# A change to a kernel

A Trainium2 kernel in raw Bass. Each change is traced through the code before it is run; then its result is given, and at the end why.

## The inputs

From the reference program:

~~~python
D_MODEL = 1024
BATCH = 1
SEQ = 1024
DEPTH = 1
CHUNK = 64
N_MEM = 256
RMS_EPS = 1e-6
ATT_HEADS = 16
ATT_KV_HEADS = 2
ATT_HEAD_DIM = 64
ATT_GROUP = ATT_HEADS // ATT_KV_HEADS
ATT_DIM = ATT_HEADS * ATT_HEAD_DIM
KV_DIM = ATT_KV_HEADS * ATT_HEAD_DIM
ATT_WINDOW = 128
WIN_CHUNKS = ATT_WINDOW // CHUNK
BAND = WIN_CHUNKS * CHUNK
NEG_INF = -1e30
RWKV_HEAD = 64
RWKV_HEADS = D_MODEL // RWKV_HEAD
RWKV_DIM = RWKV_HEADS * RWKV_HEAD
LORA_W = 64
LORA_A = 64
LORA_G = 128
RWKV_SHIFT_SIZES = (RWKV_DIM, RWKV_DIM, RWKV_DIM, LORA_W, LORA_A, LORA_G)
RWKV_SHIFT_DIM = 3 * RWKV_DIM + LORA_W + LORA_A + LORA_G
GN_EPS = 64e-5
IN_SIZES = (ATT_DIM, KV_DIM, KV_DIM, RWKV_SHIFT_DIM, D_MODEL, D_MODEL)
D_IN = ATT_DIM + 2 * KV_DIM + RWKV_SHIFT_DIM + 2 * D_MODEL
X_HEADS = 4
X_HEAD_DIM = D_MODEL // X_HEADS
D_FF = 2816
kernel_name = 'hybrid_swa_sinks_rwkv7_macaron_block'
~~~

The reference program's inputs, by name, type and shape:

~~~text
x: float32 [1, 1024, 1024]
mem: float32 [1, 256, 1024]
ffn1_norm: float32 [1, 1024]
ffn1_w_gate: float32 [1, 1024, 2816]
ffn1_w_up: float32 [1, 1024, 2816]
ffn1_w_down: float32 [1, 2816, 1024]
mix_norm: float32 [1, 1024]
w_in: float32 [1, 1024, 6656]
attn_sinks: float32 [1, 16]
rwkv_mu: float32 [1, 3328]
rwkv_w0: float32 [1, 1024]
rwkv_w2: float32 [1, 64, 1024]
rwkv_a0: float32 [1, 1024]
rwkv_a2: float32 [1, 64, 1024]
rwkv_g2: float32 [1, 128, 1024]
rwkv_k_k: float32 [1, 1024]
rwkv_k_a: float32 [1, 1024]
rwkv_r_k: float32 [1, 16, 64]
rwkv_ln_w: float32 [1, 1024]
rwkv_ln_b: float32 [1, 1024]
w_out: float32 [1, 1024, 1024]
cross_norm: float32 [1, 1024]
mem_norm: float32 [1, 1024]
w_cq: float32 [1, 1024, 1024]
w_ckv: float32 [1, 1024, 2048]
w_co: float32 [1, 1024, 1024]
ffn2_norm: float32 [1, 1024]
ffn2_w_gate: float32 [1, 1024, 2816]
ffn2_w_up: float32 [1, 1024, 2816]
ffn2_w_down: float32 [1, 2816, 1024]
final_norm: float32 [1024]
~~~

## The kernel

This version passes the check below. Parts that the changes do not touch are left out, as marked.

~~~python
import concourse.bass as bass
from concourse import mybir
from contextlib import ExitStack
import numpy as np
F32 = mybir.dt.float32
F32R = mybir.dt.float32r
ACT = mybir.ActivationFunctionType
ALU = mybir.AluOpType
AX = mybir.AxisListType
# ... lines 10 to 16 stand in the diff
HALF = 512
NF = 2816 // P
CH = 64
NC = HALF // CH
PAIRS = 8
NMEM = 256
MT = NMEM // P
# ... lines 24 to 26 left out
LEVELS = [2, 4, 8, 16, 32]
# ... lines 28 to 32 left out
        "gb": 5632}
def constants():
    row, col = np.arange(P)[:, None], np.arange(P)[None, :]
    i, j = row % CH, np.arange(CH)[None, :]
# ... lines 37 to 43 stand in the diff
    parts["join1"] = joins(1, i, j)
    parts["base_upto"] = np.concatenate([joins(1, j, i), i <= j], 1)
# ... lines 46 to 52 stand in the diff
        at += a.shape[1]
    return np.concatenate([np.asarray(a, np.float32) for a in parts.values()], 1), where
def build(nc, d, out, x_spill, m_spill, h_spill, a_spill):
    table, where = constants()
    ctx = ExitStack()
    with ctx:
        def sem(name):
            return ctx.enter_context(nc.semaphore(name))
        BASE = BASE_WORDS
        arena = ctx.enter_context(nc.sbuf_tensor("arena", [P, BASE], F32))
        opened = []
        work = [None]
        bank = ctx.enter_context(nc.psum_tensor("bank", [P, 8, 512], F32))
# ... lines 66 to 92 left out
        def open_work(scope):
            work[0] = scope.enter_context(nc.sbuf_tensor(f"work{len(opened)}", [P, SBUF_WORDS - BASE], F32))
            opened.append(1)
        def c(name):
            at, n = where[name]
            return cst[:, at:at + n]
# ... lines 99 to 138 left out
        class Norm:
# ... lines 140 to 204 left out
            def dve(self, dve, squared_before=False, ready=None):
# ... lines 206 to 209 left out
                V.tensor_scalar(sums_in[:, 0:nb], bank[:, 6, 0:2 * nb].rearrange("p (a b) -> p a b", b=2), 1.0 / D,
                                RMS_EPS, ALU.mult, ALU.add).then_inc(self.averaged, 1)
# ... lines 212 to 216 left out
                for kt in range(KT):
# ... lines 218 to 221 left out
                    V.scalar_tensor_tensor(out=self.sq[kt % 2] if self.parts else self.dst[:, kt],
                                           in0=self.src[:, kt], scalar=gain(self.name, kt), in1=factor,
                                           op0=ALU.mult, op1=ALU.mult).then_inc(self.done, 1)
# ... lines 225 to 238 left out
        def ffn(done, w_gate, w_up, w_down, norm_name):
# ... lines 240 to 244 left out
            def sem(name):
                own.append(scope.enter_context(nc.semaphore(f"{name}{done}")))
                return own[-1]
            def two_parts(name, *dims):
                return [scope.enter_context(nc.sbuf_tensor(f"{name}_{part}{done}", [P, *dims], F32R))
                        for part in ("high", "low")]
            work[0] = scope.enter_context(nc.sbuf_tensor(f"ffn_work{done}", [P, raw_words + 2 * T // 2 + post_words],
# ... lines 252 to 278 left out
            def flat(t):
                return t.rearrange("p a b -> p (a b)")
# ... lines 281 to 303 left out
            with nc.Block() as block:
                @block.sync
                def _(sp):
# ... lines 307 to 319 left out
                    for i in range(4):
                        sp.dma_start(x_spill[:, 2 * i * T:2 * (i + 1) * T], flat(xT[:, 2 * i:2 * i + 2])).then_inc(
# ... lines 322 to 324 left out
                    for g in range(GROUPS):
# ... lines 326 to 330 left out
                        elif g + 2 == GROUPS:
# ... lines 332 to 334 left out
                            sp.dma_start(flat(xT), x_spill[:, :]).then_inc(s_back, 16)
# ... lines 336 to 421 left out
                def _(act):
                    A = nc.scalar.activation
# ... lines 424 to 450 left out
                    def round_input(k):
                        for kt in range(KT // 2):
# ... lines 453 to 458 left out
                            A(h[0][:, k, kt], input_at[k][:, kt], ACT.Copy).then_inc(s_bhigh, 1)
                    def copy(g, m, e):
# ... lines 461 to 463 left out
                        A(post[2 * m + e], bank[:, A_BANK[e], :], ACT.Copy).then_inc(s_copied, 1)
                    def silu(g, m):
# ... lines 466 to 472 left out
                        A(dst, src, ACT.Silu).then_inc(s_silu, 1)
# ... lines 474 to 518 left out
                def _(dve):
# ... lines 520 to 548 left out
                    def add(g, m):
                        first, bk, k = {0: (0, C_BANK, 1), 1: (4, B_BANK, 3), 2: (2, B_BANK, 6)}[m]
                        for e in range(2):
                            dve.wait_ge(s_prod, products_done(PRODUCTS * g + k, e))
                            dve.wait_ge(s_copied, 6 * g + {0: 0, 1: 4, 2: 2}[m] + e + 1)
                            V.tensor_tensor(post[first + e], bank[:, bk[e], :], post[first + e],
                                            ALU.add).then_inc(s_added, 1)
# ... lines 556 to 609 left out
                    def add_down(n):
                        if n == 0:
                            dve.wait_ge(s_back, 16)
                        for o in range(KT):
                            xs = xT[:, o, n * HALF:(n + 1) * HALF]
                            dve.wait_ge(s_down, KT * n + o + 1)
                            V.scalar_tensor_tensor(out=xs, in0=bank[:, BANK_OF[o], :], scalar=0.5, in1=xs,
                                                   op0=ALU.mult, op1=ALU.add).then_inc(s_out, 1)
# ... lines 618 to 657 left out
        def shared():
# ... lines 659 to 675 left out
            with nc.Block() as block:
# ... lines 677 to 737 left out
                def _(act):
                    def round_panel(j):
# ... lines 740 to 742 left out
                        nc.scalar.activation(pw[0][:, j % 2], panel[j % 3], ACT.Copy).then_inc(s_phigh, 1)
# ... lines 744 to 748 left out
                    for j in range(5):
# ... lines 750 to 753 left out
                        nc.scalar.activation(dst[j], bank[:, b:b + 2, :].rearrange("p a b -> p (a b)"),
                                             ACT.Copy).then_inc(s_stored, 1)
# ... lines 756 to 760 left out
                def _(dve):
                    nrm.dve(dve)
                    dve.wait_ge(s_pad, 3)
                    for j, dst in enumerate([uT, ugT]):
                        dve.wait_ge(s_stored, 4 + j)
                        nc.vector.tensor_sub(diff[:], raw[:, j, 0:T], raw[:, j, 1:T + 1]).then_inc(s_mix, 1)
                        dve.wait_ge(s_mix, 2 * j + 1)
                        nc.vector.scalar_tensor_tensor(out=dst[:], in0=diff[:], scalar=par_u[:, j:j + 1],
                                                       in1=raw[:, j, 1:T + 1], op0=ALU.mult,
                                                       op1=ALU.add).then_inc(s_mix, 1)
# ... lines 771 to 777 left out
                    nc.vector.tensor_scalar(ugT[:], ugT[:], 0.5, 0.5, ALU.mult, ALU.add).then_inc(s_u, 1)
# ... lines 779 to 781 left out
        def mixer():
            own = ExitStack()
            a = Space(xT.rearrange("p a b -> p (a b)"))
            a2 = Space(own.enter_context(nc.sbuf_tensor("mix_work", [P, free_words], F32)))
            ITER = 2 * PAIRS
# ... lines 787 to 790 left out
            prob, prob_t = a(NC, P), a(NC, P)
            base, before = ([a(NC, P) for _ in range(2)] for _ in range(2))
            assert a.at == KT * T
            scaled = a2(NC, 2, CH)
            g_out, oa, bonus = ([a2(HALF) for _ in range(2)] for _ in range(3))
            ar = [a2(NC, 3, CH) for _ in range(2)]
            zraw, zsave = a2(3, HALF + 1), a2(3, PAIRS)
            q_t, ga_t, gb_t = a2(HALF), a2(HALF), a2(HALF)
            lora = a2(2, P)
            km, rm, vm, kp = a2(HALF), a2(HALF), a2(HALF), a2(HALF)
            mixed = [km, rm, vm]
            ld, cum, pin = a2(HALF), a2(HALF), a2(HALF)
            kk, av, t1, t2, g_raw = a2(HALF), a2(HALF), a2(HALF), a2(HALF), a2(HALF)
            b_tok, k_tok, v_tok = ([a2(NC, CH) for _ in range(2)] for _ in range(3))
            state = a2(PAIRS, 2, CH)
            p1, sa = a2(CH), a2(CH)
            y_sb, yc, ysq = a2(HALF), a2(HALF), a2(HALF)
# ... lines 808 to 814 stand in the diff
            b_ch, k_ch = scaled[:, :, 0, :], scaled[:, :, 1, :]
            xt = [t[:, :, 0:CH] for t in base]
            def by_chunk(t):
                return t.rearrange("p (a b) -> p a b", a=NC)
# ... lines 819 to 825 stand in the diff
                if name not in sems:
                    sems[name] = own.enter_context(nc.semaphore(name))
                return sems[name]
            def hs(t, e):
                return t[e * CH:(e + 1) * CH]
            def over_chunks(m, n=NC):
                return m.unsqueeze(1).broadcast_to([m.shape[0], n, m.shape[1]])
            def two(bk):
                return bank[:, bk:bk + 2, :].rearrange("p a (c b) -> p (a c) b", b=P)
            def one(bk):
                return bank[:, bk, :].rearrange("p (c b) -> p c b", b=CH)
            def four(bk):
# ... lines 838 to 846 stand in the diff
            s_raw = [sem(f"mix_panel_loaded{j}") for j in range(2)]
            s_lora = sem("lora_panels_loaded")
            s_zero = sem("mix_zeroed")
            s_half = [sem(f"second_half_loaded{kt}") for kt in range(KT)]
# ... lines 851 to 853 left out
            def col(unit):
                return COLS[PROJ[unit % NP]] + (unit // NP % PAIRS) * P
            with nc.Block() as block:
                @block.sync
                def _(sp):
# ... lines 859 to 865 left out
                    def load_lora(i):
# ... lines 867 to 870 left out
                        sp.dma_start(lora[CH:P, 0, :], d["a2"][:, at:at + P]).then_inc(s_lora, 16)
                        sp.dma_start(lora[:, 1, :], d["g2"][:, at:at + P]).then_inc(s_lora, 16)
                    def write_merged(b):
                        sp.wait_ge(S("merged_ready"), b + 1)
                        at = b % PAIRS * T + b // PAIRS * HALF
                        sp.dma_start(m_spill[:, at:at + HALF], mrg[b % 2][:]).then_inc(s_mw[b % 2], 16)
                    def load_second_half():
                        sp.wait_ge(S("proj_ready"), NP * PAIRS)
                        for kt in range(KT):
                            for w in range(2):
                                sp.dma_start(hA[w][:, kt].bitcast(F32),
                                             h_spill[w, :, kt * HALF:(kt + 1) * HALF]).then_inc(s_half[kt], 16)
# ... lines 883 to 897 left out
                    for j in range(2):
                        sp.wait_ge(s_mw[j], 16 * PAIRS)
                @block.gpsimd
                def _(pool):
                    G = nc.gpsimd
# ... lines 903 to 910 left out
                    def prepare(i):
                        p, live, out = i % PAIRS, i < ITER, i > 1
                        if live:
                            pool.wait_ge(S("proj_stored"), NP * i + 3)
                            if i < PAIRS:
                                G.tensor_copy(zsave[:, :, p:p + 1], zraw[:, :, HALF:HALF + 1]).then_inc(
                                    S("edge_copied"), 1)
                            else:
                                G.tensor_copy(zraw[:, :, 0:1], zsave[:, :, p:p + 1]).then_inc(S("edge_copied"), 1)
# ... lines 920 to 924 left out
                            for j in range(3):
                                G.tensor_tensor(mixed[j][:], zraw[:, j, 0:HALF], zraw[:, j, 1:1 + HALF],
                                                ALU.subtract).then_inc(S("diff_ready"), 1)
                            pool.wait_ge(S("cum_ready"), i + 1)
                            G.tensor_tensor(pex[:], cum[:], ld[:], ALU.subtract).then_inc(
                                S("cum_before_ready"), 1)
                        next_panel(i, 0)
                        if live:
                            pool.wait_ge(S("kk_sums_stored"), i + 1)
                            G.tensor_tensor(root[:], root_in[:], minus_half[:], ALU.pow).then_inc(
                                S("kk_rooted"), 1)
                            pool.wait_ge(S("den_ready"), i + 1)
                            G.tensor_tensor(prob[:], prob[:], den.unsqueeze(2).broadcast_to([P, NC, P]),
                                            ALU.mult).then_inc(S("probs_ready"), 1)
                        next_panel(i, 1)
# ... lines 940 to 946 stand in the diff
                            pool.wait_ge(S("var_stored"), i - 1)
                            G.tensor_tensor(root[:], root_in[:], minus_half[:], ALU.pow).then_inc(
                                S("var_rooted"), 1)
# ... lines 950 to 952 left out
                    def solve(i):
                        pool.wait_ge(S("x_copied"), i + 1)
                        G.tensor_tensor(x_st[:], x_st[:], over_chunks(c("join1")), ALU.mult).then_inc(
                            S("x_joined"), 1)
# ... lines 957 to 962 stand in the diff
                    for unit in range(NP + 2):
                        subtract_panel(unit)
                    for i in range(ITER + 2):
                        prepare(i)
                        if i < ITER:
                            solve(i)
                @block.tensor
                def _(pe):
                    mm = nc.tensor.matmul
                    def heads(out, lhs, rhs, start=True, stop=True):
                        for e in range(2):
                            last = mm(hs(out, e), hs(lhs, e), hs(rhs, e), start=start, stop=stop)
                        return last
# ... lines 976 to 988 left out
                    def prepare(i):
                        live, out, more = i < ITER, i > 1, i + 1 < ITER
# ... lines 991 to 993 left out
                        def seen(name, k=1, j=1):
                            pe.wait_ge(S(name), i * k + j)
# ... lines 996 to 1007 left out
                        if more:
                            if i > 0:
                                pe.wait_ge(S("xt_added"), 10 * i)
                            project(first)
                        if out:
                            seen_out("y_stored")
                            seen_out("state_ready", NC, NC)
                            mm(bank[:, C, :], c("centre"), y_sb[:], start=True, stop=True).then_inc(
# ... lines 1016 to 1067 left out
                    def solve(i):
                        b, live, back = i - 1, i < ITER, 0 < i <= ITER
                        pb = b % PAIRS
                        cur, old = ar[i % 2], ar[b % 2]
                        base_old, before_old, xt_old = base[b % 2], before[b % 2], xt[b % 2]
                        b_old, k_old, v_old = b_tok[b % 2], k_tok[b % 2], v_tok[b % 2]
                        xt_new = xt[i % 2]
                        def seen(name, k=1, j=1):
                            pe.wait_ge(S(name), i * k + j)
                        def seen_back(name, k=1, j=1):
                            pe.wait_ge(S(name), b * k + j)
# ... lines 1079 to 1086 left out
                        def by_heads(bk, lhs, rhs, chunks):
                            for m, n in enumerate(chunks):
                                last = heads(one(bk)[:, m, :], lhs(n), rhs(n))
                            return last
                        def to_other(out, lhs, rhs):
                            for e in range(2):
                                last = mm(hs(out, 1 - e), hs(lhs, e), hs(rhs, e), start=True, stop=True)
                            return last
                        def score_slot(s):
                            every = range(NC)
                            if s == 0:
                                seen("rows_ready", 4, 4)
                                seen("oa_ready")
                                for n in every:
                                    heads(one(F0)[:, n, :], cur[:, n, 0, :], b_ch[:, n, :])
                                    last = to_other(one(F3)[:, n, :], cur[:, n, 0, :], b_ch[:, n, :])
                                last.then_inc(S("n_ready"), 1)
                            elif s == 1:
                                scores(F1, b_ch, 0).then_inc(S("b_scores_ready"), 1)
                            elif s == 2:
# ... lines 1107 to 1113 stand in the diff
                                         every).then_inc(S("b_tok_ready"), 1)
                            elif s == 4:
                                seen("x_copied")
                                scores(F3, k_ch, 0).then_inc(S("k_scores_ready"), 1)
                            elif s == 5:
# ... lines 1119 to 1124 stand in the diff
                                seen("base_stored", 2, 1)
                                by_heads(F1, lambda n: k_ch[:, n, :], lambda n: cur[:, n, 2, :],
                                         every).then_inc(S("k_tok_ready"), 1)
                        def level_slot(n, k, beside=None):
                            q = k % 2
                            chunks = range(4 * q, 4 * q + 4)
                            if k < 2:
                                if n == 0:
                                    seen("xt0_ready", 2, q + 1)
                                    if q == 0:
                                        seen("base_stored", 2, 2)
# ... lines 1136 to 1144 stand in the diff
                                        chain_step(*beside, m - 1)
                            else:
                                seen("z_stored", 10, 2 * n + 1 + q)
                                if n == 0:
                                    seen("x0_ready")
                                    if q == 0:
                                        seen("before_stored", 2, 2)
                                        seen("v_tok_stored")
                                    else:
                                        seen("b_tok_stored")
                                        seen("k_tok_stored")
                                else:
                                    seen("x_added", 8, 2 * n - 1 + q)
                                for m, at in enumerate(chunks):
                                    grown = to_other(one(TB[q])[:, m, :], x_st[:, at, :], z_st[:, at, :])
                                    if m == 3:
                                        grown.then_inc(S("xt_grown"), 1)
                                    if n < 4:
                                        last = heads(one(XB[q])[:, m, :], z_st[:, at, :], x_st[:, at, :])
                                if n < 4:
                                    last.then_inc(S("x_grown"), 1)
                        def outputs(n, part=None):
                            y = one(Y)[:, n, :]
                            if part in (None, 0):
                                heads(y, v_old[:, n, :], before_old[:, n, CH:P], stop=False)
                            if part in (None, 1):
                                heads(y, state[:, pb, n % 2, :], old[:, n, 1, :], start=False, stop=False)
                                heads(y, sa, base_old[:, n, CH:P], start=False).then_inc(S("y_ready"), 1)
                        def chain_step(n, k, part=None):
                            if k == 0:
                                if part in (None, 0):
                                    seen_back("state_ready", NC, n)
                                    heads(bank[:, C, 0:CH], before_old[:, n, 0:CH], v_old[:, n, :], stop=False)
                                    heads(bank[:, C, 0:CH], old[:, n, 0, :], state[:, pb, n % 2, :],
                                          start=False).then_inc(S("p1_ready"), 1)
                                if n > 0 and part != 0:
                                    outputs(n - 1, part and part - 1)
                            elif k == 1:
# ... lines 1183 to 1202 stand in the diff
                                level_slot(*quarter(s), beside=step)
                                continue
                            elif live:
                                level_slot(*quarter(s))
                            if step:
                                chain_step(*step)
                        if back:
                            outputs(NC - 1)
# ... lines 1211 to 1213 left out
                    for i in range(ITER + 2):
                        prepare(i)
                        if i <= ITER:
                            solve(i)
                @block.scalar
                def _(act):
                    A = nc.scalar.activation
                    def round_panel(unit):
                        if unit < UNITS:
# ... lines 1223 to 1225 left out
                            A(pw[0][:, unit % 2], raw[unit % 2], ACT.Copy).then_inc(S("panel_high"), 1)
# ... lines 1227 to 1243 left out
                    def prepare(i):
                        live, out = i < ITER, i > 1
                        p = i % PAIRS
                        def seen(name, k=1, j=1):
                            act.wait_ge(S(name), i * k + j)
# ... lines 1249 to 1254 left out
                        if out:
                            seen_out("y_ready", NC, NC)
                            A(y_sb[:], bank[:, Y, :], ACT.Copy).then_inc(S("y_stored"), 1)
                        if live:
# ... lines 1259 to 1264 left out
                            A(ld[:], ld[:], ACT.Copy, bias=C_DECAY, scale=C_DECAY).then_inc(S("ld_ready"), 1)
                            seen("mixed", 3, 1)
                            A(t1[:], km[:], ACT.Square, scale=par_of("k_k", p)).then_inc(S("kk_squared"), 1)
                            A(kk[:], km[:], ACT.Copy, scale=par_of("k_k", p)).then_inc(S("kk_unscaled"), 1)
                            seen("att_shifted")
                            A(flat(prob), flat(prob), ACT.Exp).then_inc(S("att_exp_done"), 1)
                            A(es[:], mx[:], ACT.Exp, bias=par_of("sink", p), scale=-1.0).then_inc(
                                S("att_exp_done"), 1)
                            seen("cum_ready")
                            A(pin[:], cum[:], ACT.Exp).then_inc(S("decay_ready"), 1)
                        next_unit(0)
                        if live:
                            seen("cum_before_ready")
                            A(pinv[:], cum[:], ACT.Exp, scale=-1.0).then_inc(S("decay_ready"), 1)
                            A(pex[:], pex[:], ACT.Exp).then_inc(S("exclusive_ready"), 1)
                        if out:
                            seen_out("centred")
                            A(ysq[:], bank[:, C, :], ACT.Square).then_inc(S("yc_squared"), 1)
                            A(yc[:], bank[:, C, :], ACT.Copy).then_inc(S("yc_stored"), 1)
                        if live:
                            seen("lora_ready", 2, 2)
                            A(g_raw[:], bank[:, F0, :], ACT.Copy, scale=0.5).then_inc(S("g_stored"), 1)
                        next_unit(1)
                        next_unit(2)
                        if live:
                            seen("probs_transposed")
                            A(flat(prob_t), flat(bank[:, F2:F2 + 2, :]), ACT.Copy, scale=0.5).then_inc(
                                S("prob_t_stored"), 1)
                        next_unit(3)
                        if live:
                            seen("bonus_used")
                            A(bonus[i % 2][:], bonus[i % 2][:], ACT.Identity, bias=par_of("ln_b", p),
                              scale=1.0).then_inc(S("bonus_ready_ln"), 1)
                        next_unit(4)
# ... lines 1299 to 1304 stand in the diff
                            act.wait_ge(S(name), b * NC + n + 1)
# ... lines 1306 to 1311 stand in the diff
                                A(flat(b_tok[i % 2]), bank[:, P1, :], ACT.Copy).then_inc(S("b_tok_stored"), 1)
                            elif live and s == 6:
                                seen("v_tok_ready")
                                A(flat(v_tok[i % 2]), bank[:, F0, :], ACT.Copy).then_inc(S("v_tok_stored"), 1)
# ... lines 1316 to 1329 stand in the diff
                    round_panel(1)
                    for unit in range(NP):
                        store(unit)
                        round_panel(unit + 2)
                    for i in range(ITER + 2):
                        prepare(i)
                        if i <= ITER:
                            solve(i)
                @block.vector
                def _(dve):
# ... lines 1340 to 1345 left out
                    def after(step):
                        dve.wait_ge(S("dve_step"), step)
                    def prepare(i):
                        live, out = i < ITER, i > 1
                        p, b2 = i % PAIRS, i - 2
                        cur = ar[i % 2]
                        def seen(name, k=1, j=1):
                            dve.wait_ge(S(name), i * k + j)
                        def seen_out(name, k=1, j=1):
                            dve.wait_ge(S(name), b2 * k + j)
                        def mix(j, mu):
                            seen("diff_ready", 3, j + 1)
                            V.scalar_tensor_tensor(out=mixed[j][:], in0=mixed[j][:], scalar=par_of(mu, p),
                                                   in1=zraw[:, j, 1:1 + HALF], op0=ALU.mult,
                                                   op1=ALU.add).then_inc(S("mixed"), 1)
                        def store_var():
                            seen_out("var_ready")
                            V.tensor_scalar(root_in[:], bank[:, Y, 0:8].rearrange("p (a b) -> p a b", a=4),
                                            1.0 / CH, GN_EPS, ALU.mult, ALU.add).then_inc(S("var_stored"), 1)
                        if live:
# ... lines 1366 to 1382 left out
                            V.tensor_tensor_scan(cum[:], c("keep"), ld[:], 0.0, ALU.mult,
                                                 ALU.add).then_inc(S("cum_ready"), 1)
# ... lines 1385 to 1403 left out
                            V.tensor_tensor(k_ch, by_chunk(kp), by_chunk(pinv), ALU.mult).then_inc(
                                S("rows_ready"), 1)
                            seen("kk_rooted")
                            V.tensor_copy(spread, root[:].unsqueeze(3).broadcast_to([P, 4, 2, CH])).then_inc(
                                S("kk_spread"), 1)
                            V.tensor_tensor(cur[:, :, 1, :], by_chunk(rm), by_chunk(pin), ALU.mult).then_inc(
                                S("rows_ready"), 1)
                            V.scalar_tensor_tensor(out=t1[:], in0=rm[:], scalar=par_of("r_k", p), in1=kp[:],
                                                   op0=ALU.mult, op1=ALU.mult).then_inc(S("rk_ready"), 1)
# ... lines 1413 to 1421 left out
                            V.scalar_tensor_tensor(out=cur[:, :, 0, :], in0=by_chunk(kk), scalar=-1.0,
                                                   in1=by_chunk(pex), op0=ALU.mult, op1=ALU.mult).then_inc(
                                                       S("rows_ready"), 1)
                            after(made)
                            V.scalar_tensor_tensor(out=b_ch, in0=by_chunk(t2), scalar=0.5, in1=by_chunk(pinv),
                                                   op0=ALU.mult, op1=ALU.mult).then_inc(S("rows_ready"), 1)
                        if out:
# ... lines 1429 to 1431 left out
                            V.tensor_copy(spread, root[:].unsqueeze(3).broadcast_to([P, 4, 2, CH])).then_inc(
                                S("var_spread"), 1)
                        if out:
                            pb = b2 % PAIRS
# ... lines 1436 to 1440 left out
                            made = mark(V.scalar_tensor_tensor(out=yc[:], in0=yc[:], scalar=par_of("ln_w", pb),
                                                               in1=bonus[b2 % 2][:], op0=ALU.mult, op1=ALU.add))
# ... lines 1443 to 1448 left out
                        if live:
# ... lines 1450 to 1452 left out
                            V.scalar_tensor_tensor(out=oa[i % 2][:], in0=ga_t[:], scalar=1.0, in1=bank[:, F0, :],
                                                   op0=ALU.add, op1=ALU.mult).then_inc(S("oa_ready"), 1)
                            dve.wait_ge(S("proj_stored"), NP * i + 6)
                            seen("g_stored")
                            V.scalar_tensor_tensor(out=g_out[i % 2][:], in0=gb_t[:], scalar=1.0, in1=g_raw[:],
                                                   op0=ALU.add, op1=ALU.mult).then_inc(S("g_gated"), 1)
                            seen("bonus_ready")
                            V.tensor_tensor(bonus[i % 2][:], bank[:, F2, :], vm[:], ALU.mult).then_inc(
                                S("bonus_used"), 1)
                    def solve(i):
                        b, live, back = i - 1, i < ITER, 0 < i <= ITER
                        pb = b % PAIRS
                        base_new, before_new, xt_new = base[i % 2], before[i % 2], xt[i % 2]
                        def seen(name, k=1, j=1):
                            dve.wait_ge(S(name), i * k + j)
                        def seen_back(name, k=1, j=1):
                            dve.wait_ge(S(name), b * k + j)
                        def part(t, q):
                            return t[:, 4 * q:4 * q + 4]
                        def store_base(q):
                            seen("b_scores_ready", 2, q + 1)
                            V.tensor_tensor(part(base_new, q), four((F1, F2)[q]), over_chunks(c("base_upto"), 4),
                                            ALU.mult).then_inc(S("base_stored"), 1)
                            seen("base_stored", 2, q + 1)
                            V.tensor_tensor(part(xt_new, q), part(xt_new, q), over_chunks(c("stack_ident"), 4),
                                            ALU.add).then_inc(S("xt0_ready"), 1)
                        def store_before(q):
# ... lines 1480 to 1526 stand in the diff
                    V.memset(state[:], 0.0).then_inc(s_zero, 1)
                    dve.wait_ge(s_zero, 3)
                    dve.wait_ge(S("halves_ready"), 3)
                    for i in range(ITER + 2):
                        prepare(i)
                        if i <= ITER:
# ... lines 1533 to 1581 left out
        def cross():
# ... lines 1583 to 1585 left out
            work[0] = scope.enter_context(nc.sbuf_tensor("cross_work", [P, f32_words], F32))
            def two_parts(name, *dims):
                return [scope.enter_context(nc.sbuf_tensor(f"{name}_{part}", [P, *dims], F32R))
# ... lines 1589 to 1602 left out
            prob, prob_t = rc(8, NMEM), rc(MT, T)
# ... lines 1604 to 1614 left out
            def flat(t):
                return t.rearrange("p a b -> p (a b)")
            def load(sp, slot, view):
                sp.dma_start(raw[slot][:], view).then_inc(s_pan[slot], 16)
            def round_high(act, slot, k, pair):
# ... lines 1620 to 1622 left out
                nc.scalar.activation(pw[0][:, slot], raw[slot][:], ACT.Copy).then_inc(s_whigh, 1)
# ... lines 1624 to 1627 left out
            def round_source(act, n, kt):
                nc.scalar.activation(src[0][:, kt], oT[:, kt], ACT.Copy).then_inc(s_shigh, 1)
# ... lines 1630 to 1635 left out
            with nc.Block() as block:
                @block.sync
                def _(sp):
# ... lines 1639 to 1643 left out
                    for j in range(2):
                        load(sp, j, w_out[:, :, j * P:(j + 1) * P])
                        sp.dma_start(flat(oT[:, 4 * j:4 * j + 4, :]),
                                     m_spill[:, 4 * j * T:4 * (j + 1) * T]).then_inc(s_merged[j], 16)
# ... lines 1648 to 1650 left out
                    sp.dma_start(flat(xT), x_spill[:, :]).then_inc(s_x, 16)
# ... lines 1652 to 1685 left out
                def _(act):
# ... lines 1687 to 1689 left out
                    for j in range(16):
# ... lines 1691 to 1698 left out
                        if j < 8:
                            nc.scalar.activation(kT[:, j, :], src_bank, ACT.Copy).then_inc(s_kvs, 1)
                        else:
                            nc.scalar.activation(v_all[:, :, (j - 8) * P:(j - 7) * P],
                                                 src_bank.rearrange("p (a b) -> p a b", b=P),
                                                 ACT.Copy).then_inc(s_kvs, 1)
                @block.vector
                def _(dve):
                    for g in range(4):
                        dve.wait_ge(s_tr, g + 1)
                        nc.vector.tensor_copy(flat(memT[:, 2 * g:2 * g + 2, :]), bank[:, g, :]).then_inc(s_ev, 1)
                    nm.dve(dve)
                    nm.wait(dve)
            def project(done, w):
                k0 = 16 * done
                with nc.Block() as block:
# ... lines 1715 to 1756 left out
                    def _(dve):
                        if not done:
                            dve.wait_ge(s_x, 16)
                        for o in range(KT):
                            dve.wait_ge(s_ready, k0 + o + 1)
                            nc.vector.tensor_tensor(xT[:, o, :], flat(bank[:, 2 * (o % 4):2 * (o % 4) + 2, :]),
                                                    xT[:, o, :], ALU.add).then_inc(s_padd, 1)
# ... lines 1764 to 1774 left out
            with nc.Block() as block:
# ... lines 1776 to 1843 left out
                def _(act):
                    A = nc.scalar.activation
                    def store_q(i, t):
                        act.wait_ge(s_ready, i * 2 + (KT + t + 1))
                        A(qh[:, t, :], flat(bank[:, 4 + 2 * t:6 + 2 * t, :]), ACT.Copy).then_inc(s_qs, 1)
                    def head(i, last_head):
                        A(vh[:], v_all[:, :, ds(i * NMEM, NMEM)], ACT.Copy).then_inc(s_vs, 1)
                        act.wait_ge(s_sh, i + 1)
                        A(flat(prob), flat(prob), ACT.Exp, scale=1.0 / 16).then_inc(s_exp, 1)
# ... lines 1853 to 1861 left out
                        for m in range(MT):
                            act.wait_ge(s_pt, i * 2 + (m + 1))
                            A(prob_t[:, m, :], flat(bank[:, 2 * m:2 * m + 2, :]), ACT.Copy).then_inc(s_pts, 1)
# ... lines 1865 to 1875 left out
                def _(dve):
# ... lines 1877 to 1879 left out
                    with dve.Fori(0, XH) as i:
                        step = [0]
# ... lines 1882 to 1939 left out
~~~

## The check

Each version is built for the chip and then run in the instruction-level simulator with its race detector on. The run must end, and the outputs must be finite and agree with the reference within bounds. A version can fail by a data race, a semaphore race, a deadlock, NaN or inf, wrong values, a read of memory that it has not written, or a refusal by the build. The simulator fills memory that was never written with NaN and refuses most reads of bytes that still belong to an earlier tile.

## Change 1, to the kernel above

~~~diff
--- before.py
+++ after.py
@@ -10,7 +10,7 @@
 ds = bass.ds
 P = 128
 SBUF_WORDS = 53200
-BASE_WORDS = 10180
+BASE_WORDS = 10116
 D = 1024
 KT = D // P
 T = 1024
@@ -37,7 +37,6 @@
     parts = {"ident": row == col, "stack_ident": i == j, "bd_ones": row // CH == col // CH,
              "ones": np.ones((P, 2)), "dist": np.abs(i + CH - col),
              "neg_slope": -2.0 ** (-8.0 * (2 * np.arange(PAIRS)[None, :] + row // CH + 1) / 16),
-             "col_before_row": j < i,
              "keep": np.ones((P, 1)) * (np.arange(HALF)[None, :] % CH != 0)}
     def joins(m, a, b):
         return (a // (2 * m) == b // (2 * m)) & ((a // m) % 2 == 1) & ((b // m) % 2 == 0)
@@ -46,7 +45,7 @@
     parts["before_upto"] = np.concatenate([i < j, i <= j], 1)
     parts["centre"] = (row == col) - (row // CH == col // CH) / CH
     for m in LEVELS:
-        parts[f"join{m}T"] = joins(m, j, i)
+        parts[f"join{m}"] = joins(m, i, j)
     where, at = {}, 0
     for name, a in parts.items():
         where[name] = (at, a.shape[1])
@@ -808,7 +807,6 @@
             mrg = [a2(HALF) for _ in range(2)]
             alibi = a2(P)
             mx, es, den = a2(NC), a2(NC), a2(NC)
-            pend = [a2(NC) for _ in range(2)]
             root_in, root, minus_half = a2(4, 2), a2(4, 2), a2(4, 2)
             half = a2(3, PAIRS)
             spread = a2(4, 2, CH)
@@ -819,7 +817,8 @@
             def flat(t):
                 return t.rearrange("p a b -> p (a b)")
             work = flat(prob)
-            n_st, z_st, x_st = by_chunk(work[:, 0:HALF]), by_chunk(work[:, HALF:T]), by_chunk(flat(prob_t)[:, 0:HALF])
+            x_st, z_st = by_chunk(flat(prob_t)[:, 0:HALF]), by_chunk(work[:, HALF:T])
+            n_st, n_raw = [by_chunk(work[:, 0:HALF]), by_chunk(flat(prob_t)[:, HALF:T])], by_chunk(t2)
             pex, pinv = ld, cum
             sems = {}
             def S(name):
@@ -838,9 +837,8 @@
                 return bank[:, bk, :].rearrange("p (c b) -> p c b", b=P)
             P0, P1, F0, F1, F2, F3, C, Y = range(8)
             ZB, TB, XB = (F2, F3), (P0, P1), (F0, F1)
-            SCORES, FIRST_CHAIN = 8, 4
+            SCORES, CHAIN = 8, 3 * NC
             SLOTS = SCORES + 4 * len(LEVELS)
-            assert SLOTS == FIRST_CHAIN + 3 * NC
             TERMS = 3 * KT
             def quarter(s):
                 return divmod(s - SCORES, 4)
@@ -940,7 +938,6 @@
                         if live:
                             pool.wait_ge(S("decay_ready"), 2 * i + 1)
                             ends = by_chunk(pin)[:, :, CH - 1:CH]
-                            G.tensor_copy(pend[i % 2].unsqueeze(2), ends).then_inc(S("ends_ready"), 1)
                             G.tensor_tensor(ar[i % 2][:, :, 2, :], over_chunks(c("stack_ident")),
                                             ends.broadcast_to([P, NC, CH]), ALU.mult).then_inc(S("ends_ready"), 1)
                         if out:
@@ -957,6 +954,12 @@
                         pool.wait_ge(S("x_joined"), i + 1)
                         G.tensor_tensor(x_st[:], x_st[:], over_chunks(c("stack_ident")), ALU.add).then_inc(
                             S("x0_ready"), 1)
+                        pool.wait_ge(S("n_copied"), i + 1)
+                        for n in range(1, len(LEVELS)):
+                            if n > 1:
+                                pool.wait_ge(S("z_ready"), 10 * i + 2 * n - 2)
+                            G.tensor_tensor(n_st[n % 2][:], n_raw, over_chunks(c(f"join{LEVELS[n]}")),
+                                            ALU.mult).then_inc(S("n_masked"), 1)
                     G.memset(zraw[:, :, 0:1], 0.0).then_inc(s_zero, 1)
                     G.memset(minus_half[:], -0.5).then_inc(s_zero, 1)
                     pool.wait_ge(s_zero, 3)
@@ -1107,7 +1110,7 @@
                                 seen("bonus_used")
                                 scores(F2, b_ch, 1).then_inc(S("b_scores_ready"), 1)
                             elif s == 3:
-                                seen("ends_ready", 2, 2)
+                                seen("ends_ready")
                                 if i + 1 < ITER:
                                     pe.wait_ge(S("proj_stored"), NP * (i + 2))
                                 by_heads(P1, lambda n: b_ch[:, n, :], lambda n: cur[:, n, 2, :],
@@ -1119,6 +1122,7 @@
                                 scores(P0, k_ch, 1).then_inc(S("k_scores_ready"), 1)
                             elif s == 6:
                                 seen("n_stored")
+                                seen("n_copied")
                                 by_heads(F0, lambda n: vm[:, n * CH:(n + 1) * CH], lambda n: c("stack_ident"),
                                          every).then_inc(S("v_tok_ready"), 1)
                             else:
@@ -1136,9 +1140,10 @@
                                     else:
                                         seen("before_stored", 2, 1)
                                 else:
+                                    seen("n_masked", 4, n)
                                     seen("xt_added", 10, 2 * n - 1 + q)
                                 for m, at in enumerate(chunks):
-                                    last = to_other(one(ZB[q])[:, m, :], n_st[:, at, :], xt_new[:, at, :])
+                                    last = to_other(one(ZB[q])[:, m, :], n_st[n % 2][:, at, :], xt_new[:, at, :])
                                     if m == 3:
                                         last.then_inc(S("z_ready"), 1)
                                     if beside and m > 0:
@@ -1183,20 +1188,22 @@
                                 if part in (None, 0):
                                     seen_back("p1_stored", NC, n + 1)
                                     heads(bank[:, C, CH:2 * CH], xt_old[:, n, :], p1).then_inc(S("sa_ready"), 1)
-                            else:
-                                if part in (None, 0):
-                                    seen_back("sa_stored", NC, n + 1)
+                                if part in (None, 1):
                                     heads(bank[:, C, 2 * CH:3 * CH], k_old[:, n, :], v_old[:, n, :], stop=False)
-                                if part in (None, 1):
-                                    heads(bank[:, C, 2 * CH:3 * CH], b_old[:, n, :], sa, start=False).then_inc(
-                                        S("state_sum_ready"), 1)
+                                if part in (None, 2):
+                                    heads(bank[:, C, 2 * CH:3 * CH], old[:, n, 2, :], state[:, pb, n % 2, :],
+                                          start=False, stop=False)
+                            elif part in (None, 0):
+                                seen_back("sa_stored", NC, n + 1)
+                                heads(bank[:, C, 2 * CH:3 * CH], b_old[:, n, :], sa, start=False).then_inc(
+                                    S("state_sum_ready"), 1)
                         if back:
                             seen_back("xt_added", 10, 10)
                             if i > 1:
                                 pe.wait_ge(S("yc_stored"), i - 1)
                                 pe.wait_ge(S("merged_ready"), i - 1)
                         for s in range(SLOTS):
-                            step = divmod(s - FIRST_CHAIN, 3) if back and s >= FIRST_CHAIN else None
+                            step = divmod(s, 3) if back and s < CHAIN else None
                             if live and s < SCORES:
                                 score_slot(s)
                             elif live and quarter(s)[1] < 2:
@@ -1299,6 +1306,7 @@
                         next_unit(5)
                     def solve(i):
                         b, live, back = i - 1, i < ITER, 0 < i <= ITER
+                        pb = b % PAIRS
                         def seen(name):
                             act.wait_ge(S(name), i + 1)
                         def seen_back(name, n):
@@ -1306,6 +1314,7 @@
                         if live:
                             seen("n_ready")
                             A(flat(x_st), bank[:, F3, :], ACT.Copy).then_inc(S("x_copied"), 1)
+                            A(flat(n_raw), bank[:, F0, :], ACT.Copy).then_inc(S("n_copied"), 1)
                         for s in range(SLOTS):
                             if live and s == 3:
                                 seen("b_tok_ready")
@@ -1316,14 +1325,22 @@
                             elif live and s == 7:
                                 seen("k_tok_ready")
                                 A(flat(k_tok[i % 2]), bank[:, F1, :], ACT.Copy).then_inc(S("k_tok_stored"), 1)
-                            if back and s >= FIRST_CHAIN:
-                                n, k = divmod(s - FIRST_CHAIN, 3)
+                            if back and s < CHAIN:
+                                n, k = divmod(s, 3)
                                 if k == 0:
                                     seen_back("p1_ready", n)
                                     A(p1[:], bank[:, C, 0:CH], ACT.Copy).then_inc(S("p1_stored"), 1)
                                 elif k == 1:
                                     seen_back("sa_ready", n)
                                     A(sa[:], bank[:, C, CH:2 * CH], ACT.Copy).then_inc(S("sa_stored"), 1)
+                                else:
+                                    seen_back("state_sum_ready", n)
+                                    A(state[:, pb, (n + 1) % 2, :], bank[:, C, 2 * CH:3 * CH],
+                                      ACT.Copy).then_inc(S("state_ready"), 1)
+                            if live and s >= SCORES and quarter(s)[1] < 2:
+                                n, q = quarter(s)
+                                act.wait_ge(S("z_ready"), 10 * i + 2 * n + 1 + q)
+                                A(z_st[:, 4 * q:4 * q + 4], one(ZB[q])[:, 0:4], ACT.Copy).then_inc(S("z_stored"), 1)
                     act.wait_ge(s_zero, 3)
                     act.wait_ge(S("halves_ready"), 3)
                     round_panel(0)
@@ -1480,47 +1497,34 @@
                             seen("k_scores_ready", 2, q + 1)
                             V.tensor_tensor(part(before_new, q), four((F3, P0)[q]), over_chunks(c("before_upto"), 4),
                                             ALU.mult).then_inc(S("before_stored"), 1)
-                        def level_slot(n, k):
-                            q = k % 2
-                            if k < 2:
-                                seen("z_ready", 10, 2 * n + 1 + q)
-                                V.tensor_tensor(part(z_st, q), one(ZB[q])[:, 0:4], over_chunks(c(f"join{LEVELS[n]}T"), 4),
-                                                ALU.mult).then_inc(S("z_stored"), 1)
+                        def level_slot(n, q):
+                            def columns(t, odd):
+                                return t.rearrange("p c (b two m) -> p c b two m", two=2, m=LEVELS[n])[:, :, :, odd]
+                            seen("xt_grown", 10, 2 * n + 1 + q)
+                            if n > 0:
+                                seen("xt_added", 10, 2 * n - 1 + q)
                             else:
-                                seen("xt_grown", 10, 2 * n + 1 + q)
+                                seen("xt0_ready", 2, q + 1)
+                            xt_q, x_q = columns(part(xt_new, q), 1), columns(part(x_st, q), 0)
+                            V.tensor_tensor(xt_q, columns(one(TB[q])[:, 0:4], 1), xt_q, ALU.add).then_inc(
+                                S("xt_added"), 1)
+                            if n < 4:
+                                seen("x_grown", 8, 2 * n + 1 + q)
                                 if n > 0:
-                                    seen("xt_added", 10, 2 * n - 1 + q)
-                                else:
-                                    seen("xt0_ready", 2, q + 1)
-                                V.tensor_tensor(part(xt_new, q), one(TB[q])[:, 0:4], part(xt_new, q),
-                                                ALU.add).then_inc(S("xt_added"), 1)
-                                if n < 4:
-                                    seen("x_grown", 8, 2 * n + 1 + q)
-                                    if n > 0:
-                                        seen("x_added", 8, 2 * n - 1 + q)
-                                    V.tensor_tensor(part(x_st, q), one(XB[q])[:, 0:4], part(x_st, q),
-                                                    ALU.add).then_inc(S("x_added"), 1)
-                        for s in range(SLOTS):
-                            if live:
-                                if s == 0:
-                                    seen("n_ready")
-                                    V.tensor_tensor(n_st[:], one(F0), over_chunks(c("col_before_row")),
-                                                    ALU.mult).then_inc(S("n_stored"), 1)
-                                elif s in (1, 2):
-                                    store_base(s - 1)
-                                elif s in (4, 5):
-                                    store_before(s - 4)
-                                elif s >= SCORES:
-                                    level_slot(*quarter(s))
-                            if back and s >= FIRST_CHAIN:
-                                n, k = divmod(s - FIRST_CHAIN, 3)
-                                if k == 2:
-                                    seen_back("state_sum_ready", NC, n + 1)
-                                    seen_back("state_ready", NC, n)
-                                    V.scalar_tensor_tensor(out=state[:, pb, (n + 1) % 2, :], in0=state[:, pb, n % 2, :],
-                                                           scalar=pend[b % 2][:, n:n + 1],
-                                                           in1=bank[:, C, 2 * CH:3 * CH], op0=ALU.mult,
-                                                           op1=ALU.add).then_inc(S("state_ready"), 1)
+                                    seen("x_added", 8, 2 * n - 1 + q)
+                                V.tensor_tensor(x_q, columns(one(XB[q])[:, 0:4], 0), x_q, ALU.add).then_inc(
+                                    S("x_added"), 1)
+                        if live:
+                            seen("n_ready")
+                            V.tensor_tensor(n_st[0][:], one(F0), over_chunks(c("join2")), ALU.mult).then_inc(
+                                S("n_stored"), 1)
+                            for q in range(2):
+                                store_base(q)
+                            for q in range(2):
+                                store_before(q)
+                            for n in range(len(LEVELS)):
+                                for q in range(2):
+                                    level_slot(n, q)
                     for j, name in enumerate(("w0", "a0", "k_a")):
                         V.tensor_scalar(half[:, j, :], par[:, PAR.index(name), :], 0.5, None,
                                         ALU.mult).then_inc(S("halves_ready"), 1)
~~~

### Trace

1. The diff in order.
   - `BASE_WORDS` goes 10180 → 10116. `col_before_row` (64 columns) is dropped, and `join{m}T` = joins(m, j, i) becomes `join{m}` = joins(m, i, j).
   - `pend` is removed. `n_st` becomes two buffers (prob first half, prob_t second half), and `n_raw` is `t2`.
   - The chain moves from slots 4..27 to slots 0..23.
   - GpSimd: one `ends_ready` per iteration, and four new masking ops incrementing `n_masked`.
   - TensorE: waits on `ends_ready`, `n_copied` and `n_masked`. `k_old` and the state decay product move to chain k = 1, and only the `b_old` product stays at k = 2. All of these target bank C.
   - ScalarE: a new copy of F0 to `n_raw`, the state write, and the `z_st` copies.
   - VectorE: level adds on half the columns, the state update removed, the first mask `join2`.

2. Space and constants. Constants shrink by 64 words, equal to the drop in `BASE_WORDS`. The work area gains 64 words and loses two `pend` tiles of 8. `join1` exists separately, and LEVELS yields join2..join32, so each `c(f"join...")` resolves. This closes.

3. Is masking N beforehand the same as masking z afterwards? At level m, `xt_new` is block diagonal with blocks of m, so a column stays within its m-block. Masking N by joins(m, i, j) gives the same z as masking N^T·XT by joins(m, j, i). z is nonzero only in even-block rows and odd-block columns. x^T z therefore fills odd columns and z^T x fills even columns, matching `columns(...,1)` for xt and `columns(...,0)` for x. At m = 2 the view is 4 chunks, 16 blocks, 2 elements: three free dims. At m = 32 there is one block. Values hold.

4. Are the `n_st` buffers reused too early? Level 0 uses n_st[0], stored by VectorE, and slot 6 waits `n_stored`. GpSimd n = 1 writes n_st[1] after `n_copied`. The old `prob_t` is done, because slot 0 waits `oa_ready` before `n_ready`. n = 2 overwrites n_st[0] after z_ready 10i+2, both halves of level 0. n = 3 waits 10i+4 and n = 4 waits 10i+6. The TensorE wait is 4i+n on `n_masked`. All counts agree.

5. Is `t2` free for `n_raw`? Its printed reader is the `b_ch` op, the fourth `rows_ready`, which slot 0 awaits before `n_ready`. The next VectorE prepare comes after xt_grown of level 4, which TensorE issues after waiting n_masked 4i+4. By that wait the four masks have read `t2`. Closed.

6. State decay. `old[:, n, 2, :]` is stack_ident times the chunk-end decay, so its product with `state[..., n % 2, :]` is the per-channel scaling. Group flags: `k_old` starts with start=True, decay has start=False, and `b_old` start=False after `sa_stored`. No other start in C falls between, since p1 and sa are already finished groups. The ScalarE write of state[(n+1)%2] follows state_sum_ready(n). outputs(n-1), which reads that same slot, was issued at k = 0 of step n, before it. Closed.

7. Does GpSimd overwrite `ar[...,2]` while the chain reads it? The last chain slot is 23, before level 4's slots 24..27. In prepare(i+1) GpSimd waits `cum_ready`, which VectorE posts after solve(i), and that waited the last xt_grown. Closed by that order.

8. Deadlock check. Slot 0: ScalarE copies x and N, then waits p1_ready. TensorE slot 1 waits p1_stored. Slot 2 waits sa_stored(0), and ScalarE slot 2 stores state. Slot 3 waits state_ready n = 1. ScalarE slot 3 first waits b_tok_ready, which TensorE posts before its chain step. Middle slot 8: z_ready q=0 comes at m = 3, with chain step (2,2) part 0 at m = 1. ScalarE takes state, then z. Slot 10 waits z_stored from slot 8. Slot 23 is step (7,2). No cycle appears.

9. z_st reuse: ScalarE's next z copy waits z_ready of the next level, issued after the previous level's readers. The ZB banks are refilled only after z_stored was waited for by TensorE. Closed.

10. Bank C at chain k = 1. The lines are `heads(bank[:, C, CH:2 * CH], xt_old[:, n, :], p1).then_inc(S("sa_ready"), 1)` and then `heads(bank[:, C, 2 * CH:3 * CH], k_old...)`, with no wait between. ScalarE, on that same `sa_ready`, runs `A(sa[:], bank[:, C, CH:2 * CH], ACT.Copy)`. Is anything ordering the read against the writes? For i = 1, n = 0, slot 1, k = 1 with part None: sa_ready becomes 1, and TensorE at once writes columns 128..191 of bank C on both head halves, followed by the decay product. The ScalarE read covers columns 64..127 on all 128 partitions, hence the same bank and quadrants. The `sa_stored` wait comes only at k = 2. The removed code waited `sa_stored` before the `k_old` product, so that guard has gone. The columns are disjoint, but the Trainium skill's PSUM page says a TensorE write and a ScalarE read of one bank and quadrant collide whatever the address, raise an error and give wrong reads. The suspicion stands.

11. Does the interleaved form avoid it? For a k = 1 step beside a level slot, such as s = 13 (4,1), part 0 gives sa. One z product for two heads follows, then part 1 writes C. Spacing is not a wait, so the pair stays unordered.

12. Bank F0. VectorE reads `one(F0)` after `n_ready` to form n_st[0]. ScalarE reads F0 into `n_raw` after the same `n_ready` and its F3 copy. Neither waits for the other. Bytes are only read, so no data hazard exists, but the same PSUM page counts ScalarE-read with VectorE-read on one bank as a collision. Slot 6 waits `n_stored` and `n_copied`, which protects the later F0 write only.

13. Other banks: XB and TB reads by VectorE come after xt_grown and x_grown. With n < 4 the xt_grown increment precedes the last XB matmul, but that is another bank and x_grown is awaited before XB is read. Fine.

14. Weighing. Arithmetic, counts, reuse and progress hold. What remains are two unordered bank sharings: F0 read by two engines, met first in solve(0), and C written by TensorE while ScalarE may read `sa`, met from solve(1) slot 1 on. The C case follows directly from losing the `sa_stored` guard. The forecast is a PSUM bank conflict, tempered because the bytes themselves never overlap.

Verdict before the run: it fails with a data race (chance of passing: 36 in 100).

### Result

The version failed with a data race.

~~~text
PsumBankConflict: PSUM bank conflict (core 0): Activation READ(bank) and the earlier DVE READ(bank) both use PSUM bank 2, partitions 0-31, and nothing orders them: the earlier instruction is DVE instruction #345 and engine Activation is only synchronized with DVE instructions through #344.
Prior Instruction I-22057 : DVE TensorTensor wait:S[n_ready]>=1 out=[dt.float32@arena_set+3972:[[10116, 128], [1, 512]]] in=[dt.float32@bank_set+1024:[[4096, 128], [1, 512]], dt.float32@arena_set+1418:[[10116, 128], [0, 8], [1, 64]]] op=AluOpType.mult  update:S[n_stored]++1
Current Instruction I-19854 : ACT Activation out=[dt.float32@mix_work_set+15643:[[24524, 128], [1, 512]]] in=[dt.float32@bank_set+1024:[[4096, 128], [1, 512]], 0, 1, 0] func=ActivationFunctionType.Copy  update:S[n_copied]++1
~~~

## Trying a fix

Step 12 found it: bank 2 is F0, DVE's `n_st[0]` mask incrementing `n_stored` against Activation's `n_raw` copy incrementing `n_copied`. The copy must await `n_stored`. Step 10's unguarded writes to bank C after `sa_ready` are the same slip and need `sa_stored` first.

~~~diff
--- before.py
+++ after.py
@@ -1189,13 +1189,14 @@
                                     seen_back("p1_stored", NC, n + 1)
                                     heads(bank[:, C, CH:2 * CH], xt_old[:, n, :], p1).then_inc(S("sa_ready"), 1)
+                            else:
+                                if part in (None, 0):
+                                    seen_back("sa_stored", NC, n + 1)
+                                    heads(bank[:, C, 2 * CH:3 * CH], k_old[:, n, :], v_old[:, n, :], stop=False)
                                 if part in (None, 1):
-                                    heads(bank[:, C, 2 * CH:3 * CH], k_old[:, n, :], v_old[:, n, :], stop=False)
-                                if part in (None, 2):
                                     heads(bank[:, C, 2 * CH:3 * CH], old[:, n, 2, :], state[:, pb, n % 2, :],
                                           start=False, stop=False)
-                            elif part in (None, 0):
-                                seen_back("sa_stored", NC, n + 1)
-                                heads(bank[:, C, 2 * CH:3 * CH], b_old[:, n, :], sa, start=False).then_inc(
-                                    S("state_sum_ready"), 1)
+                                if part in (None, 2):
+                                    heads(bank[:, C, 2 * CH:3 * CH], b_old[:, n, :], sa, start=False).then_inc(
+                                        S("state_sum_ready"), 1)
                         if back:
                             seen_back("xt_added", 10, 10)
@@ -1315,4 +1316,5 @@
                             seen("n_ready")
                             A(flat(x_st), bank[:, F3, :], ACT.Copy).then_inc(S("x_copied"), 1)
+                            seen("n_stored")
                             A(flat(n_raw), bank[:, F0, :], ACT.Copy).then_inc(S("n_copied"), 1)
                         for s in range(SLOTS):
~~~

`n_stored` rises once per iteration and needs only `n_ready`, so the new ScalarE wait closes no cycle. At k = 2 all three products follow `sa_stored`; the three interleaved parts 0, 1 and 2 still run once each, in group order, and `state_sum_ready` stays last. No space changes. The remaining risk is a hazard hidden behind the first message, likely in left-out uses of banks or of `t2`. Chance of passing: 84 in 100.

The patched version passed the check.

The run confirms that the patched version builds, ends and agrees with the reference; it was not run on a chip. The patch cures F0's double read. The hunk for C was not tested alone. The patch gives up the overlap of the two F0 reads and the change's early `k_old` and decay products, now after `sa_stored`. The forecast says `n_stored` "needs only `n_ready`"; VectorE must also finish `prepare(i)` first, which closes no cycle, since ScalarE's own `prepare(i)` already awaits `bonus_used`.

## Why change 1 failed

The deciding rule comes from the message and from the Trainium skill's PSUM page. That page measured ScalarE-read with VectorE-read on one bank and quadrant: the collision error is raised and colliding reads mostly return wrong data. A chip is therefore harmed whenever the two reads overlap in time; how often they would here is not run. Before the change, the printed lines had VectorE alone reading F0 at that point.

The trace in hindsight. The forecast was right. Step 12 decided it, and step 14 placed the F0 pair first, in `solve(0)`. Step 14's ground that "the bytes themselves never overlap" is false for that pair, since both printed inputs read the same 512 words; it holds only for C. Even there the rule goes by bank and quadrant, so it gave no reason to temper the forecast. Step 12's "no data hazard exists" is false in the same way, since two colliding reads can return wrong data although neither writes. Step 4's claim that the old `prob_t` is done rests partly on left-out lines. Step 10's second fault was never reported by a run, since the check stopped earlier and the patched version mends both places at once, but the code supports it.

To carry over. When a change lets a second engine read or write a PSUM bank, check that something orders the two accesses wherever they share a quadrant. The order may come from a wait on the other's completion semaphore or through a chain of such waits. A common wait on the producer orders neither reader against the other.
